# A change to a kernel

A Trainium2 kernel in raw Bass. Each change is traced through the code before it is run; then its result is given, and at the end why.

## The inputs

From the reference program:

~~~python
D_MODEL = 1024
BATCH = 1
SEQ = 512
DEPTH = 1
DEC_BATCH = 8
DEC_SEQ = 8
PAST_LEN = 1024
PAGE_SIZE = 128
MIX_DIM = D_MODEL
ATTN_DIM = MIX_DIM // 2
CONV_CH = MIX_DIM - ATTN_DIM
HEAD_DIM = 64
N_HEADS = ATTN_DIM // HEAD_DIM
N_KV_HEADS = 2
GQA_GROUP = N_HEADS // N_KV_HEADS
KV_DIM = N_KV_HEADS * HEAD_DIM
WINDOW = 128
ATTN_BLOCK = WINDOW
CONV_WIDTH = 31
IN_DIM = ATTN_DIM + 2 * KV_DIM + 2 * CONV_CH
SPLITS = [ATTN_DIM, ATTN_DIM + KV_DIM, ATTN_DIM + 2 * KV_DIM, ATTN_DIM + 2 * KV_DIM + CONV_CH]
PEER_HEADS = 8
N_KEYS = 128
N_EXPERTS = N_KEYS * N_KEYS
PEER_TOPK = 16
PEER_QDIM = 256
PEER_HALF = PEER_QDIM // 2
PEER_CHUNK = 128
EPS = 1e-6
NEG = -1e30
kernel_name = "hymba_swa_sink_conformer_peer_step"
_drawn_inputs = setup_inputs
def setup_inputs(seed: int = 0) -> dict:
    key = jax.random.key(seed)
    ks = jax.random.split(key, 24)
    f32 = jnp.float32
    wbuf = min(WINDOW, PAST_LEN)
    nrm = lambda k, shape, scale: jax.random.normal(k, shape, f32) * scale
    gain = lambda k, shape: 1.0 + 0.02 * jax.random.normal(k, shape, f32)
    return {
        'x_prompt': nrm(ks[0], (BATCH, SEQ, D_MODEL), 1.0),
        'x_sample': nrm(ks[1], (DEC_BATCH, DEC_SEQ, D_MODEL), 1.0),
        'cache_k': nrm(ks[2], (DEPTH, DEC_BATCH, wbuf, N_KV_HEADS, HEAD_DIM), 1.0),
        'cache_v': nrm(ks[3], (DEPTH, DEC_BATCH, wbuf, N_KV_HEADS, HEAD_DIM), 1.0),
        'state_conv': nrm(ks[4], (DEPTH, DEC_BATCH, CONV_WIDTH - 1, CONV_CH), 0.5),
        'norm1_g': gain(ks[5], (DEPTH, D_MODEL)),
        'w_in': nrm(ks[6], (DEPTH, D_MODEL, IN_DIM), D_MODEL ** -0.5),
        'q_norm_g': gain(ks[7], (DEPTH, HEAD_DIM)),
        'k_norm_g': gain(ks[8], (DEPTH, HEAD_DIM)),
        'attn_sinks': nrm(ks[9], (DEPTH, N_HEADS), 0.5),
        'conv_w': nrm(ks[10], (DEPTH, CONV_WIDTH, CONV_CH), CONV_WIDTH ** -0.5),
        'conv_b': nrm(ks[11], (DEPTH, CONV_CH), 0.02),
        'conv_ln_g': gain(ks[12], (DEPTH, CONV_CH)),
        'conv_ln_b': nrm(ks[13], (DEPTH, CONV_CH), 0.02),
        'conv_pw_w': nrm(ks[14], (DEPTH, CONV_CH, CONV_CH), CONV_CH ** -0.5),
        'attn_out_g': gain(ks[15], (DEPTH, ATTN_DIM)),
        'conv_out_g': gain(ks[16], (DEPTH, CONV_CH)),
        'w_out': nrm(ks[17], (DEPTH, MIX_DIM, D_MODEL), MIX_DIM ** -0.5),
        'norm2_g': gain(ks[18], (DEPTH, D_MODEL)),
        'peer_wq': nrm(ks[19], (DEPTH, D_MODEL, PEER_HEADS * PEER_QDIM), D_MODEL ** -0.5),
        'peer_keys': nrm(ks[20], (DEPTH, PEER_HEADS, 2, N_KEYS, PEER_HALF), PEER_HALF ** -0.5),
        'peer_u': nrm(ks[21], (DEPTH, N_EXPERTS, D_MODEL), D_MODEL ** -0.5),
        'peer_v': nrm(ks[22], (DEPTH, N_EXPERTS, D_MODEL), 0.5),
    }
def setup_inputs(seed=0):
    import zlib
    import numpy as np
    out = dict(_drawn_inputs(seed))
    spreads = {}
    factors = {'k_norm_g': 2.861, 'attn_sinks': 3.561, 'conv_ln_b': 2.704}
    for name, (base, spread) in spreads.items():
        noise = np.random.default_rng([zlib.crc32(name.encode()), seed]).standard_normal(out[name].shape)
        drawn = base * np.exp(spread * noise) if base else spread * noise
        out[name] = __import__('jax').numpy.asarray(drawn.astype(out[name].dtype))
    for name, factor in factors.items():
        out[name] = (out[name] * factor).astype(out[name].dtype)
    return out
~~~

## The kernel

This version passes the check below. Parts that the changes do not touch are left out, as marked.

~~~python
import math
from contextlib import ExitStack
import concourse.bass as bass
from concourse import mybir
ALU = mybir.AluOpType
ACT = mybir.ActivationFunctionType
F32 = mybir.dt.float32
F32R = mybir.dt.float32r
I32 = mybir.dt.int32
U32 = mybir.dt.uint32
BF16 = mybir.dt.bfloat16
AX_X = mybir.AxisListType.X
P = 128
D = 1024
DC = D // P
# ... lines 16 to 29 left out
PH = 8
NM = 2 * PH
# ... lines 32 to 35 left out
RING = 4
HALF = T // 2
DT = 384
# ... lines 39 to 82 left out
GELU_IN_V = {13: 1}
A_ORDER = [_m for _i in range(PH) for _m in (_i, _i + PH)]
def row_of(r, u, v):
    table, r = (u, r) if r < UROW else (v, r - UROW)
    return (0, r, table) if r < NPICK else (1, r - NPICK, table)
COLS = {}
_at = 0
for _n, _w in (("g1", DC), ("g2", DC), ("ga", CC), ("gc", CC), ("qg", 1), ("kg", 1), ("cb", CC), ("lg", CC),
               ("lb", CC), ("cw", CC * TAPS), ("sinkp", NH), ("sinks", 1), ("iota", NKEY)):
    COLS[_n] = _at
    _at += _w
NCOL = _at
BLOCKS = ["K", "Q0", "Q1", "Q2", "Q3", "V"]
for _c in range(CC):
    BLOCKS += [f"val{_c}", f"gate{_c}"]
ROW_WO = len(BLOCKS) + 2
BLOCKS += ["woa0", "woa1", "pw0", "pw1"] + [f"woa{_m}" for _m in range(2, DC)] + [f"wob{_m}" for _m in range(DC)]
BLOCKS += [f"wqb{_m}" for _m in range(9)] + ["pwb0", "pwb1", "wqb9", "wqb10"]
BLOCKS += [f"wo{_m}" for _m in range(DC)] + [f"wqb{_m}" for _m in range(11, NM)] + [f"wqa{_m}" for _m in A_ORDER]
def block_row(n):
    name = BLOCKS[n]
    if name[:2] == "wo":
        return ROW_WO + int(name[-1])
    if name[:2] == "pw":
        return ROW_WO - 2 + int(name[-1])
    return ROW_WO + DC + int(name[3:]) if name[:2] == "wq" else n
def block_use(n):
    name = BLOCKS[n]
    if name[:3] == "val":
        return f"glu{2 * int(name[3:])}"
# ... lines 113 to 118 stand in the diff
def psum_plan():
    plan = [("ms1", 6, 7), ("K", 0, 1), ("Q0", 2, 3), ("Kn", 6, 7), ("Q1", 4, 5), ("Q0n", 6, 7), ("Q2", 0, 1),
            ("Q1n", 6, 7), ("Q3", 2, 3), ("Q2n", 6, 7), ("V", 4, 5), ("Q3n", 6, 7)]
    plan += [("glu0", 0, 1), ("S0", 4, 5)]
    for u in range(CC):
        plan += [(f"glu{2 * u + 1}", 2, 3), (f"PT{u}", 6, 7), (f"S{u + 1}", 4, 5)]
        plan += [(f"glu{2 * u + 2}", 0, 1) if u < CC - 1 else ("taps", 0, 1), (f"O{u}", 6)]
    plan += [("PT4", 6, 7), ("S5", 4, 5), ("O4", 6), ("PT5", 6, 7), ("O5", 6)]
    plan += [("mean", 2), ("msA", 4), ("var", 3), ("woa0", 0), ("woa1", 1), ("pw0", 5), ("pw1", 6), ("pw2", 7), ("pw3", 2)]
    plan += [("woa2", 3), ("woa3", 0), ("msC", 4), ("woa4", 1), ("woa5", 5), ("woa6", 6), ("woa7", 7)]
    plan += [(f"wob{m}", (2, 3, 0, 1, 5, 2, 3, 5)[m]) for m in range(DC)]
    query = [(f"wqb{m}", 6 + m % 2) for m in range(NM)]
    score = [(f"scb{m}", 6 + m % 2 if m < 3 else 1 if m < 7 else 4 if m < 10 else 0) for m in range(NM - 1)]
    score += [(f"scb{NM - 1}", 7)]
    plan += [("ms2", 4), ("S6", 0, 1), query[0], query[1], score[0], ("SS", 2, 3), ("PT6", 4, 5), ("S7", 0, 1), query[2], score[1]]
    plan += [("O6", 5), query[3], score[2], ("PT7", 4, 5), query[4], score[3], ("O7", 5), ("meanb", 4)]
    plan += [query[5], score[4], ("PTS", 2, 3), query[6], score[5], ("varb", 5), ("OS", 4), query[7], score[6]]
    plan += [query[8], score[7], ("msAb", 0), ("pwb0", 1), ("pwb1", 2), ("pwb2", 3), ("pwb3", 5), query[9], score[8], ("msCb", 0)]
    plan += [query[10], score[9]] + [(f"wo{m}", (1, 2, 3, 5)[m % 4]) for m in range(DC)] + [("ms2b", 4)]
    for m in range(11, NM):
        plan += [query[m], score[m - 1]]
    for k, m in enumerate(A_ORDER):
        plan += [(f"wqa{m}", k % 2), (f"sca{A_ORDER[k - 1]}", 2 + (k - 1) % 2) if k else score[NM - 1]]
    plan += [(f"sca{A_ORDER[-1]}", 3)]
    plan += [(f"xt{TA}", 0, 1), (f"xt{TB}", 0, 1)]
    plan += [(f"tr{t}", t) for t in range(DTI)] + [(f"ht{TA}", 4, 5), (f"ht{TB}", 2, 3)]
    return plan
def hymba_peer(nc, xT_d, wblk_d, cols_d, maskp_d, masks_d, ident_d, ckT_d, cv_d, state_d, keysT_d, u_d, v_d, uT_d,
               gm_d, y_d, pk_d, pv_d, pc_d, sk_d, sv_d, sc_d):
    use = {}
    held = {}
    after = {}
# ... lines 151 to 156 left out
        after[name] = [n for n in {last[b]: 0 for b in banks} if n]
        for b in banks:
            last[b] = name
    with ExitStack() as ctx:
        def sb(name, shape, dt=F32):
            return ctx.enter_context(nc.sbuf_tensor(name, shape, dt))[:]
        def sem(name):
            return ctx.enter_context(nc.semaphore(name))
        ps = [ctx.enter_context(nc.psum_tensor(f"ps{i}", [P, 1024], F32)) for i in range(4)]
        hT = sb("hT", [P, DC, T])
        with ExitStack() as gemms:
            def eb(name, shape, dt=F32):
                return gemms.enter_context(nc.sbuf_tensor(name, shape, dt))[:]
            xn = eb("xn", [P, DC, T])
            wring = eb("wring", [P, RING, D])
            q2T = eb("q2T", [P, 2, T])
            keysT = eb("keysT", [P, NM, NKEY])
        with ExitStack() as gates:
            def gb(name, shape, dt=F32):
                return gates.enter_context(nc.sbuf_tensor(name, shape, dt))[:]
# ... lines 177 to 180 left out
        with ExitStack() as picking:
            picking.enter_context(nc.sbuf_tensor("until_gates", [P, 9 * D], F32))
# ... lines 183 to 194 left out
        with ExitStack() as mixer:
            def mb(name, shape, dt=F32):
                return mixer.enter_context(nc.sbuf_tensor(name, shape, dt))[:]
# ... lines 198 to 205 left out
        with ExitStack() as u_tiles:
            xh = u_tiles.enter_context(nc.sbuf_tensor("xh", [P, DC, DT], F32R))[:]
            xl = u_tiles.enter_context(nc.sbuf_tensor("xl", [P, DC, DT], F32R))[:]
        Gl_even = sb("Gl_even", [P, NBLK, JG, TBLK])
        gest = sb("gest", [P, 2, 2 * DT])
        hi = sb("hi", [P, 2, D], F32R)
        lo = sb("lo", [P, 2, D], F32R)
# ... lines 213 to 218 left out
        tsv = sb("tsv", [P, len(TILES), NM, TOPK])
        tsi = sb("tsi", [P, len(TILES), NM, TOPK], U32)
        with ExitStack() as late:
            def lb(name, shape, dt=F32):
                return late.enter_context(nc.sbuf_tensor(name, shape, dt))[:]
# ... lines 224 to 248 left out
        with ExitStack() as routing:
            def rb(name, shape, dt=F32):
                return routing.enter_context(nc.sbuf_tensor(name, shape, dt))[:]
# ... lines 252 to 264 left out
        def high_of(s):
            if s < U_GATE and s % 3 == 2:
                return hi_third
            return hi[:, (s % 3 if s < U_GATE else s % 2), :]
# ... lines 269 to 281 left out
        w_in = [sem(f"w_landed{i}") for i in range(RING)]
# ... lines 283 to 289 left out
        s_rs = sem("rstd_ready")
        s_xn = sem("xn_ready")
        s_xg = sem("x_times_gain_ready")
        s_kc = sem("k_chunk_used")
        s_kr = sem("k_scaled")
        s_sqk = sem("sq_qk_ready")
        s_qk = sem("qk_ready")
        s_v = sem("v_ready")
        s_sig = sem("sigmoid_ready")
        s_glu = sem("glu_ready")
        s_stpad = sem("state_landed")
        s_pz = sem("pad_zeroed")
        s_conv_a = sem("conv_group_a")
        s_conv_b = sem("conv_group_b")
        s_tap = sem("tap_weights_ready")
        s_nm = sem("negmax_ready")
        s_ex = sem("exp_ready")
        s_p = sem("probs_ready")
        s_pt = sem("probsT_ready")
        s_at = sem("attn_out_ready")
        s_sqa = sem("sqA_ready")
        s_dm = sem("centred_ready")
        s_sqc = sem("sq_centred_ready")
        s_ln = sem("ln_ready")
        s_sw = sem("swish_ready")
        s_craw = sem("conv_raw_ready")
        s_sqcr = sem("sq_conv_raw_ready")
        s_mg = sem("merged_ready")
        s_h = sem("h_ready")
        s_sqh = sem("sqh_ready")
# ... lines 320 to 325 stand in the diff
        s_xl = sem("xl_ready")
        s_kf = sem("keys_as_floats")
        s_kx = sem("keys_expanded")
        s_kt3 = sem("picksT_ready")
        g_in = [sem(f"row_landed{i}") for i in range(SLOTS)]
        g_used = sem("row_used")
        s_hu2 = sem("hu_done")
        s_gel = sem("gelu_rows_ready")
        s_ab = sem("onehots_ready")
        s_ag = sem("gates_applied")
        s_gmm = sem("gate_batch_built")
        s_gev = sem("gate_batch_copied")
        s_gst = [sem(f"gate_block_stored{i}") for i in range(2)]
        r_in = [sem(f"raw_landed{i}") for i in range(RAWS)]
        s_hi = sem("hi_ready")
        s_lo = sem("lo_ready")
        s_hud = sem("hu_dense_ready")
        s_ge = sem("gelu_dense_ready")
        s_ges = [sem(f"gelu_stored{i}") for i in range(2)]
        e_in = [sem(f"gelu_landed{i}") for i in range(EP)]
        s_gk = sem("last_gates_copied")
        s_gl = [sem(f"gates_landed{i}") for i in range(2)]
        s_mu = sem("act_dense_ready")
        s_ah = sem("ah_ready")
        s_al = sem("al_ready")
        s_vd = sem("v_tile_used")
        s_yd = sem("y_dense_copied")
        s_hr = sem("residual_transposed")
        s_hk = sem("residual_kept")
        s_ad = sem("act_chain")
# ... lines 356 to 365 left out
        def _(sp):
# ... lines 367 to 380 left out
            def load_block(n):
                if n >= RING:
                    pair, done = use[block_use(n - RING)]
                    sp.wait_ge(R[pair], done)
                if BLOCKS[n][:3] in ("woa", "wob"):
                    cut = (D // 2) * (BLOCKS[n][2] == "b")
                    sp.dma_start(wring[:, n % RING, 0:D // 2],
                                 wblk_d[block_row(n)][:, cut:cut + D // 2]).then_inc(w_in[n % RING], 16)
                else:
                    sp.dma_start(wring[:, n % RING, :], wblk_d[block_row(n)]).then_inc(w_in[n % RING], 16)
# ... lines 391 to 421 left out
            for n in range(len(BLOCKS)):
# ... lines 423 to 431 left out
                if BLOCKS[n] == "pw0":
                    small_outputs()
                if BLOCKS[n] == "wo4":
# ... lines 435 to 455 left out
            for n in range(NKEY):
# ... lines 457 to 464 left out
                if n % JG in GL_TILES and n // JG + 1 < NG:
                    load_gates(n // JG + 1, 2 * GL_TILES.index(n % JG))
# ... lines 467 to 481 left out
        def _(pe):
            nblk = [0]
            def take(name):
                for earlier in after[name]:
                    bank, n = use[earlier]
                    pe.wait_ge(F[bank], n)
                return region(name), R[use[name][0]]
            def gemm(name, rhs, kc=DC, cut=0, last=True, made=None, base=0):
                out, ready = take(name)
                n = nblk[0]
                if cut == 0:
                    pe.wait_ge(w_in[n % RING], 16 * (n // RING + 1))
                for k in range(kc):
                    if made is not None:
                        pe.wait_ge(made, base + k + 1)
                    w = wring[:, n % RING, (cut + k) * P:(cut + k + 1) * P]
# ... lines 498 to 501 left out
                if last:
                    nblk[0] += 1
            def group_gemm(name, src, kc, cut=0, last=True, made=None, base=0):
                out, ready = take(name)
                n = nblk[0]
                if cut == 0:
                    pe.wait_ge(w_in[n % RING], 16 * (n // RING + 1))
                for k in range(kc):
# ... lines 510 to 512 left out
                    mm = nc.tensor.matmul(out[:, 0:rhs.shape[1]], wring[:, n % RING, (cut + k) * P:(cut + k + 1) * P],
                                          rhs, start=(k == 0), stop=(k == kc - 1))
                mm.then_inc(ready, 1)
                if last:
                    nblk[0] += 1
            def means(name, ones, src, n, made):
                out, ready = take(name)
# ... lines 520 to 525 left out
            def group_means(name, src, n, made=None, base=0):
                out, ready = take(name)
# ... lines 528 to 538 left out
            out, ready = take("K")
            pe.wait_ge(w_in[0], 16)
            for k in range(DC):
                pe.wait_ge(s_xg, k + 1)
                w = wring[:, 0, k * P:(k + 1) * P]
# ... lines 544 to 547 left out
            nblk[0] += 1
# ... lines 549 to 553 left out
            out, ready = take("V")
            n = nblk[0]
            pe.wait_ge(w_in[n % RING], 16 * (n // RING + 1))
            for t, (t0, w) in enumerate(TILES):
                for k in range(DC):
                    mm = nc.tensor.matmul(out[0:w, t * P:(t + 1) * P], xn[:, k, t0:t0 + w],
                                          wring[:, n % RING, k * P:(k + 1) * P], start=(k == 0), stop=(k == DC - 1))
            mm.then_inc(ready, 1)
            nblk[0] += 1
            norm_qk(4)
            def conv_taps(i):
                c = CC - 1
                if i == 0:
                    take("taps")
# ... lines 568 to 578 left out
            def unit_scores(u):
                t, g = u // 2, u % 2
                rows = slice(g * HD, (g + 1) * HD)
                k0 = 0 if t else WIN
                out, ready = take(f"S{u}")
# ... lines 584 to 588 left out
            def unit_transposes(u):
                k0 = 0 if u // 2 else WIN
                pe.wait_ge(s_p, u + 1)
                out, ready = take(f"PT{u}")
# ... lines 593 to 597 left out
            def unit_values(u):
                t, g = u // 2, u % 2
                rows = slice(g * HD, (g + 1) * HD)
                k0 = 0 if t else WIN
                pe.wait_ge(s_pt, u + 1)
                out, ready = take(f"O{u}")
# ... lines 604 to 640 left out
            group_means("mean", lambda k: cacc[:, k, :], CC, s_conv_a)
            group_means("var", conv_a, CC, s_sqc)
            group_gemm("woa0", attn_a, CC, made=s_mg)
            group_gemm("woa1", attn_a, CC)
            for m in range(CC):
                group_gemm(f"pw{m}", lambda k: cacc[:, k, :], CC, cut=(m % 2) * CC, last=(m % 2 == 1), made=s_sw)
            group_gemm("woa2", attn_a, CC)
            group_gemm("woa3", attn_a, CC)
            group_means("msC", conv_a, CC, s_sqcr)
            for m in range(4, DC):
                group_gemm(f"woa{m}", attn_a, CC)
            group_gemm("wob0", conv_a, CC, made=s_mg, base=CC)
            group_gemm("wob1", conv_a, CC)
            def square_mean(name, m, base, t0, w):
                if m == 0:
                    take(name)
                out, ready = region(name), R[use[name][0]]
                pe.wait_ge(s_sqh, base + m + 1)
                mm = nc.tensor.matmul(out[:, 0:w], on1024[:, :], xn[:, m, t0:t0 + w], start=(m == 0), stop=(m == DC - 1))
                if m == DC - 1:
                    mm.then_inc(ready, 1)
            def summed_mean(name, ones, src, n):
                out, ready = take(name)
                pe.wait_ge(s_sum, n)
                nc.tensor.matmul(out[:, 0:src.shape[1]], ones[:, :], src, start=True, stop=True).then_inc(ready, 1)
            for m in range(DC - 1):
                square_mean("ms2", m, 0, 0, DT)
                if m + 2 < DC:
                    group_gemm(f"wob{m + 2}", conv_a, CC)
            pe.wait_ge(s_cache, 48)
# ... lines 671 to 676 stand in the diff
                nblk[0] += 1
                pe.wait_ge(w_in[n % RING], 16 * (n // RING + 1))
                for k in range(DC):
                    if name in ("wqb0", "wqa0"):
                        pe.wait_ge(s_xn2, (t0 > 0) * DC + k + 1)
                    mm = nc.tensor.matmul(out[:, 0:w], wring[:, n % RING, k * P:(k + 1) * P], xn[:, k, t0:t0 + w],
                                          start=(k == 0), stop=(k == DC - 1))
                mm.then_inc(ready, 1)
            def scores(kind, m, tiles):
                pair, n = use[f"wq{kind}{m}"]
                pe.wait_ge(F[pair], n)
                out, ready = take(f"sc{kind}{m}")
                for i, t in enumerate(tiles):
                    t0, w = TILES[t]
                    mm = nc.tensor.matmul(out[0:w, i * P:(i + 1) * P], q2T[:, m % 2, t0:t0 + w], keysT[:, m, :],
                                          start=True, stop=True)
                mm.then_inc(ready, 1)
            def scores_a(k):
                m = A_ORDER[k]
                bank, n = use[f"wqa{m}"]
                pe.wait_ge(F[bank], n)
                out, ready = take(f"sca{m}")
                rows = slice(k % 2 * NS, (k % 2 + 1) * NS)
                nc.tensor.matmul(out[:, 0:P], q2T[:, k % 2, DT:SEQ], keysT[:, m, :], start=True, stop=True)
                nc.tensor.matmul(out[rows, P:2 * P], q2T[:, k % 2, SEQ:T], keysT[:, m, :], start=True,
                                 stop=True).then_inc(ready, 1)
            def token_rows(name, t, src, copies=1):
                t0, w = TILES[t]
                out, ready = take(name)
                for i in range(copies):
# ... lines 707 to 713 left out
            def dense_u(n):
# ... lines 715 to 718 left out
                for c in range(DC):
                    w = slice(c * P, (c + 1) * P)
                    for k, (a, b) in enumerate(((high_of(n), xh), (high_of(n), xl), (lo[:, n % 2, :], xh))):
                        mm = nc.tensor.matmul(out, a[:, w], b[:, c, :], start=(c == 0 and k == 0),
                                              stop=(c == DC - 1 and k == 2))
                mm.then_inc(s_hud, 1)
            def sample_scores():
                out, ready = take("SS")
                for b in range(NDB):
                    for g in range(NKV):
                        grp, slot = b // 2, (b % 2) * 2 + g
                        rows = slice(g * HD, (g + 1) * HD)
                        o = out[slot * 32:slot * 32 + 32, (grp // 2) * 512 + (grp % 2) * 192:]
                        q = qS[rows, b * 32:(b + 1) * 32]
                        nc.tensor.matmul(o[:, 0:WIN], q, ckT[rows, b, :], start=True, stop=True)
                        mm = nc.tensor.matmul(o[:, WIN:WIN + NS], q, kT[rows, SEQ:T], start=True, stop=True)
                mm.then_inc(ready, 1)
            def sample_transposes():
                pe.wait_ge(s_p, 9)
                out, ready = take("PTS")
                for grp in range(4):
                    nc.tensor.transpose(out[:, grp * P:(grp + 1) * P], Pb[:, grp * 192:grp * 192 + WIN], ident[:, :])
                    mm = nc.tensor.transpose(out[0:NS, 512 + grp * P:512 + (grp + 1) * P],
                                             Pb[:, grp * 192 + WIN:(grp + 1) * 192], ident[:, :])
                mm.then_inc(ready, 1)
            def sample_values():
                pe.wait_ge(s_pt, 9)
                out, ready = take("OS")
                for b in range(NDB):
                    c = slice(b * 2 * 32, (b + 1) * 2 * 32)
                    nc.tensor.matmul(out[:, c], cv[:, b, :], PTb[:, c], start=(b == 0), stop=False, skip_group_check=True)
                nc.tensor.matmul(out[:, 0:512], vtok[0:NS, 4, :], PTb[0:NS, 512:1024], start=False, stop=True,
                                 skip_group_check=True).then_inc(ready, 1)
# ... lines 752 to 758 stand in the diff
            block_b(0)
            block_b(1)
            unit_transposes(6)
            unit_scores(7)
            block_b(2)
            unit_values(6)
            block_b(3)
            unit_transposes(7)
            block_b(4)
            unit_values(7)
            summed_mean("meanb", on512, rsb[:, 0, :], 1)
            block_b(5)
            sample_transposes()
            block_b(6)
            summed_mean("varb", on512, mgb[:, CC, :], 2)
            sample_values()
            block_b(7)
            block_b(8)
            summed_mean("msAb", on512, mgb[:, 0, :], 3)
            for m in range(CC):
                group_gemm(f"pwb{m}", lambda k: caccb[:, k, :], CC, cut=(m % 2) * CC, last=(m % 2 == 1), made=s_sw, base=CC)
            block_b(9)
            summed_mean("msCb", on512, mgb[:, CC, :], 4)
            block_b(10)
            for m in range(DC):
                group_gemm(f"wo{m}", lambda k: mgb[:, k, :], DC, made=None if m else s_mg, base=DC)
            block_b(11)
            summed_mean("ms2b", on1024, xn[:, 0, DT:T], 5)
            for m in range(12, NM):
                block_b(m)
            for k, m in enumerate(A_ORDER):
                queries(f"wqa{m}", DT, GT)
                if k:
                    scores_a(k - 1)
                else:
                    scores("b", NM - 1, range(DTI))
            scores_a(NM - 1)
            pe.wait_ge(s_xl, DC)
            for m in (NM - 2, NM - 1):
# ... lines 798 to 805 left out
            for t in range(DTI):
                pe.wait_ge(s_top, 2 * (t + 3))
                out, ready = take(f"tr{t}")
# ... lines 809 to 838 left out
            for n in range(NKEY):
                pe.wait_ge(s_lo, NKEY + n + 1)
                pe.wait_ge(s_al, n + 1)
                for t in range(DTI):
                    w = slice(t * P, (t + 1) * P)
                    if n == 0:
                        pe.wait_ge(s_hk, t + 1)
                    for k, (a, b) in enumerate(((ah, hi), (ah, lo), (al, hi))):
# ... lines 847 to 853 left out
        def _(act):
# ... lines 855 to 879 left out
            for i, name in enumerate(["K", "Q0", "Q1", "Q2", "Q3"]):
                for j in range(8 * i, min(8 * i + 8, TAPS)):
                    nc.scalar.activation(taps[:, j, :], ident[:, :], ACT.Copy,
# ... lines 883 to 892 left out
            nc.scalar.activation(vtok[:, 0:4, :], p[:, 0:512].rearrange("p (a b) -> p a b", a=4), ACT.Copy).then_inc(s_v, 1)
            nc.scalar.activation(vtok[0:NS, 4, :], p[0:NS, 512:640], ACT.Copy).then_inc(s_v, 1)
# ... lines 895 to 905 left out
            def unit_transposed(u):
# ... lines 907 to 915 left out
                nc.scalar.activation(o, v, ACT.Copy).then_inc(s_pt, 1)
# ... lines 917 to 939 left out
            def pointwise_out(name, copy, square, w, base):
                for c in range(CC):
                    p = ready(f"{name}{c}")[:, 0:w]
                    nc.scalar.activation(copy(c), p, ACT.Copy).then_inc(s_craw, 1)
# ... lines 944 to 950 left out
            def high(s):
                act.wait_ge(r_in[s % RAWS], 16 * (s // RAWS + 1))
                nc.scalar.activation(high_of(s), raw[:, s % RAWS, :], ACT.Copy).then_inc(s_hi, 1)
# ... lines 954 to 966 left out
            for m in range(DC):
                act.wait_ge(s_xn2, m + 1)
                nc.scalar.activation(xh[:, m, :], xn[:, m, 0:DT], ACT.Copy).then_inc(s_xh, 1)
            def query_out(name, m, t0, w, before):
# ... lines 971 to 974 left out
                nc.scalar.activation(q2T[:, m % 2, t0:t0 + w], p[:, 0:w], ACT.Copy).then_inc(F[use[name][0]], 1)
            def score_out(m):
# ... lines 977 to 979 left out
                nc.scalar.activation(sm[:, m % 2, :, :], p[:, 0:DT].rearrange("p (a b) -> p a b", a=DTI),
                                     ACT.Copy).then_inc(F[use[f"scb{m}"][0]], 1)
            def score_out_a(k):
                name = f"sca{A_ORDER[k]}"
                rows = slice(k % 2 * NS, (k % 2 + 1) * NS)
                p = ready(name)
                act.wait_ge(s_l1, NM + k - 1)
                nc.scalar.activation(sm[:, k % 2, 0, :], p[:, 0:P], ACT.Copy)
                nc.scalar.activation(sm[rows, k // 2 % 2, 1, :], p[rows, P:2 * P], ACT.Copy).then_inc(F[use[name][0]], 1)
            def token_rows(name, t, dst, copies=1):
                w = TILES[t][1] * copies
                p = ready(name)
                nc.scalar.activation(dst[0:w, t - TA, :], p[0:w, :], ACT.Copy).then_inc(F[use[name][0]], 1)
            def expand_keys(t):
                act.wait_ge(s_kf, RANKED.index(t) + 1)
                n = 2 * heads(t) * TOPK
                nc.scalar.activation(first(keyx, "l k", l=n, k=TOPK),
                                     keyf[:, 0:n].unsqueeze(2).broadcast_to([P, n, TOPK]), ACT.Copy).then_inc(s_kx, 1)
            def gate_exp(t):
                act.wait_ge(s_top, 2 * RANKED.index(t) + 1)
                g = ijg[:, t, 2, 0:heads(t) * TOPK]
                nc.scalar.activation(g, g, ACT.Exp).then_inc(s_ex, 1)
            def step(n):
                act.wait_ge(s_hud, n + 1)
                k = n // 2
                if k >= 2 and n % 2 == 0:
                    act.wait_ge(s_ges[k % 2], 16 * (k // 2))
                nc.scalar.activation(gest[:, k % 2, (n % 2) * DT:(n % 2 + 1) * DT],
                                     ps[3][:, (n % 2) * 512:(n % 2) * 512 + DT], ACT.Gelu).then_inc(s_ge, 1)
                if n + 3 < U_GATE:
                    high(n + 3)
                elif n + 2 >= U_GATE:
                    high(n + 2)
                if n in EXP_AFTER:
                    gate_exp(EXP_AFTER[n])
                if n in KEYS_AFTER:
                    expand_keys(KEYS_AFTER[n])
            def gelu_rows(t):
                act.wait_ge(s_hu2, t + 1)
                v = hu[:, t, 0:NPICK // (t + 1)]
                nc.scalar.activation(v, v, ACT.Gelu).then_inc(s_gel, 1)
            def sample_transposed():
                p = ready("PTS")
                bank, n = use["O7"]
                act.wait_ge(R[bank], n)
                link(nc.scalar.activation(PTb[:, 0:512], p[:, 0:512], ACT.Copy))
                nc.scalar.activation(PTb[0:NS, 512:1024], p[0:NS, 512:1024], ACT.Copy).then_inc(s_pt, 1)
                act.wait_ge(s_pt, 9)
                act.sem_inc(F[use["PTS"][0]], 1)
            def block_b(m):
# ... lines 1030 to 1035 stand in the diff
            unit_transposed(6)
            unit_exps(7)
            block_b(2)
            block_b(3)
            unit_transposed(7)
            exps(8, 4, lambda j: Pb[:, j * 192:(j + 1) * 192], None, 0)
            block_b(4)
            squares(lambda c: mgb[:, CC + c, :], lambda c: caccb[:, c, :], s_dm, CC, s_sqc)
            block_b(5)
            sample_transposed()
            block_b(6)
            root("varb", rsb[:, 1, :], GT)
            swish(lambda c: caccb[:, c, :], CC)
            act.wait_ge(s_at, 9)
            for c in range(CC):
                nc.scalar.activation(mgb[:, c, :], ATb[:, c, :], ACT.Square).then_inc(s_sqa, 1)
            block_b(7)
            block_b(8)
            root("msAb", rsb[:, 0, :], GT)
            act.wait_ge(s_mg, DC + CC)
            pointwise_out("pwb", lambda c: ATb[:, c, :], lambda c: mgb[:, CC + c, :], GT, CC)
            block_b(9)
# ... lines 1058 to 1063 stand in the diff
            for m in range(12, NM):
                block_b(m)
            for k, m in enumerate(A_ORDER):
                query_out(f"wqa{m}", k, DT, GT, f"sca{A_ORDER[k - 2]}" if k >= 2 else None)
                if k:
                    score_out_a(k - 1)
                else:
                    score_out(NM - 1)
                if k in (NM - 8, NM - 6):
                    high((k - (NM - 8)) // 2)
            score_out_a(NM - 1)
            high(2)
            for n in range(U_TOP):
                step(n)
                if n in ROWS_AFTER:
                    token_rows(f"xt{ROWS_AFTER[n]}", ROWS_AFTER[n], xtok, P // TILES[ROWS_AFTER[n]][1])
            for n in range(U_TOP, U_GATE):
                step(n)
            for t in range(DTI):
                p = ready(f"tr{t}")
                nc.scalar.activation(kT3[:, :, t * P:(t + 1) * P], p[:, 0:3 * P].rearrange("p (a b) -> p a b", a=3),
                                     ACT.Copy).then_inc(s_kt3, 1)
                act.wait_ge(s_kt3, t + 1)
                act.sem_inc(F[use[f"tr{t}"][0]], 1)
            for t in (TA, TB):
                token_rows(f"ht{t}", t, acc)
            def apply_gates(b):
                act.wait_ge(s_ab, 2 * b + 1)
                for t in range(BATCH):
                    tok = b * BATCH + t
                    ins = nc.scalar.activation(A[:, b % ABUF, t, :], A[:, b % ABUF, t, :], ACT.Copy,
                                               scale=kT3[:, 2, tok:tok + 1])
                ins.then_inc(s_ag, 1)
            def keep_gates(i):
                act.wait_ge(s_gev, (i + 1) * (TBLK // BATCH))
                nc.scalar.activation(Gl_b[:, i - NBLK // 2], Gs[:, i % 2, NKEY - JG:NKEY, :], ACT.Copy).then_inc(s_gk, 1)
# ... lines 1100 to 1102 left out
            for b in range(NBAT):
# ... lines 1104 to 1113 left out
                nc.scalar.activation(dst, src, ACT.Copy).then_inc(s_gev, 1)
# ... lines 1115 to 1124 left out
            for t in range(DTI):
                act.wait_ge(s_hr, t + 1)
                nc.scalar.activation(hT[:, :, t * P:(t + 1) * P], ps[t][:, :].rearrange("p (c d) -> p c d", c=DC),
                                     ACT.Copy).then_inc(s_hk, 1)
            keep_gates(NBLK - 1)
            def act_high(n):
                act.wait_ge(s_mu, n + 1)
                nc.scalar.activation(ah[:, n % 2, :], mt[:, n % 2, :], ACT.Copy).then_inc(s_ah, 1)
# ... lines 1133 to 1144 left out
        def _(pool):
# ... lines 1146 to 1151 left out
            for n, (part, value) in enumerate(((on1024[:, :], 1.0 / D), (on512[:, :], 1.0 / (CC * P)),
# ... lines 1153 to 1181 left out
        def _(dve):
# ... lines 1183 to 1212 left out
            for i, (name, nm) in enumerate([("K", "Kn"), ("Q0", "Q0n"), ("Q1", "Q1n"), ("Q2", "Q2n"), ("Q3", "Q3n")]):
# ... lines 1214 to 1220 left out
            def softmax_max(u, S, n, sink):
                link(nc.vector.tensor_reduce(st[:, 0, 0:n], S, AX_X, ALU.max))
                link(nc.vector.tensor_tensor(st[:, 0, 0:n], st[:, 0, 0:n], sink, ALU.max))
                link(nc.vector.tensor_tensor(st[:, 3, 0:n], sink, st[:, 0, 0:n], ALU.subtract))
# ... lines 1225 to 1282 left out
            def unit_out(u):
                t, g = u // 2, u % 2
                p = ready(f"O{u}")
                rows = slice(g * HD, (g + 1) * HD)
# ... lines 1287 to 1337 left out
            def centred(name, dst, base):
                p = ready(name)
                for c in range(CC):
                    d = dst(c)
                    nc.vector.tensor_tensor(d, d, p[:, 0:d.shape[1]], ALU.subtract).then_inc(s_dm, 1)
# ... lines 1343 to 1365 left out
            def x_low(c):
                dve.wait_ge(s_xh, c + 1)
                nc.vector.tensor_tensor(xl[:, c, :], xn[:, c, 0:DT], xh[:, c, :].bitcast(F32),
                                        ALU.subtract).then_inc(s_xl, 1)
            def low(s):
# ... lines 1371 to 1373 left out
                nc.vector.tensor_tensor(lo[:, s % 2, :], raw[:, s % RAWS, :], high_of(s).bitcast(F32),
                                        ALU.subtract).then_inc(s_lo, 1)
            centred("mean", lambda c: cacc[:, c, :], 0)
            rstd("msA", rs[:, 0, 0:DT])
            merged(lambda c: mg[:, c, 0:DT], lambda c: AT[:, c, :], "ga", rs[:, 0, 0:DT])
            rstd("var", rs[:, 1, 0:DT])
            normed(lambda c: cacc[:, c, :], rs[:, 1, 0:DT], 0)
            for i in range(5, 10):
                conv_b(i)
            attn_added(0)
            attn_added(1)
            conv_b(10)
            conv_b(11)
            attn_added(2)
            rstd("msC", rs[:, 1, 0:DT])
            dve.wait_ge(s_craw, CC)
            merged(lambda c: mg[:, CC + c, 0:DT], lambda c: AT[:, c, :], "gc", rs[:, 1, 0:DT])
            conv_b(12)
            conv_b(13)
            for m in range(3, DC):
                attn_added(m)
            for m in range(DC):
                bank, n = use[f"woa{m}"]
                dve.wait_ge(F[bank], n)
                h_added("wob", m, 0, 0, DT)
                conv_b(14 + m)
            rstd("ms2", rs[:, 0, 0:DT])
            for c in range(DC):
                second_norm(c, 0, DT, rs[:, 0, 0:DT])
            def rank(s, v, x):
                link(nc.vector.max(v[:, 0:8], s))
                link(nc.vector.max_index(x[:, 0:8], v[:, 0:8], s))
# ... lines 1406 to 1413 stand in the diff
                        rank(sm[:, m % 2, t, :], tsv[:, t, m, :], tsi[:, t, m, :])
                    dve.sem_inc(s_l1, 1)
            def ranks_a(k):
                m = A_ORDER[k]
                bank, n = use[f"sca{m}"]
                dve.wait_ge(F[bank], n)
                rank(sm[:, k % 2, 0, :], tsv[:, TA, m, :], tsi[:, TA, m, :])
                if k % 2:
                    rank(sm[:, k // 2 % 2, 1, :], tsv[:, TB, k // 2, :], tsi[:, TB, k // 2, :])
                dve.sem_inc(s_l1, 1)
            def picks(t, lows, rows=()):
                n = RANKED.index(t)
                H = heads(t)
                lists = 2 * H
                lows = list(lows)
                rows = list(rows)
                share = len(lows), len(rows)
                def pause():
                    if lows:
                        low(lows.pop(0))
                    while rows and len(rows) * share[0] > len(lows) * share[1]:
                        row(rows.pop(0))
                keys = first(keyf, "a h k", a=2, h=H, k=TOPK)
                nc.vector.tensor_copy(keys, tsi[:, t, 0:lists].rearrange("p (h a) k -> p a h k", a=2)).then_inc(s_kf, 1)
                v4 = tsv[:, t, 0:lists].rearrange("p (h a) k -> p h a k", a=2)
                sums_ = first(cand, "h c", h=H, c=NCAND)
                best, place = first(bv, "h k", h=H, k=TOPK), first(bi, "h k", h=H, k=TOPK)
                at = 0
                for a0, a1, nb in CUTS:
                    part = [P, H, a1 - a0, nb]
                    ins = nc.vector.tensor_tensor(
# ... lines 1445 to 1454 left out
                for a, step in enumerate(steps):
# ... lines 1456 to 1462 left out
                nc.vector.tensor_tensor(g3, best, best[:, :, 0:1].broadcast_to([P, H, TOPK]),
                                        ALU.subtract).then_inc(s_top, 1)
# ... lines 1465 to 1468 left out
                link(nc.vector.tensor_scalar(band, band, 1, 0, ALU.subtract, ALU.max))
# ... lines 1470 to 1526 left out
                                                   in1=acc[:, t, :], op0=ALU.mult, op1=ALU.add).then_inc(g_used, 1)
                if r == NPICK - 1 or r == UROW - 1:
                    dve.wait_ge(g_used, r + 1)
                    dve.sem_inc(s_hu2, 1)
            def activations(t, n):
                dve.wait_ge(s_gel, t + 1)
                link(nc.vector.tensor_tensor(hu[:, t, 0:n], hu[:, t, 0:n], ijg[:, TA + t, 2, 0:n], ALU.mult))
            unit_max(6)
            conv_b(22)
            conv_b(23)
            unit_div(6)
            unit_max(7)
            ranks_b(0)
            unit_div(7)
            unit_out(6)
            ranks_b(1)
            ranks_b(2)
            p = ready("SS")
            bank, n = use["PT7"]
            dve.wait_ge(R[bank], n)
            S = Pb[:, 0:768].rearrange("p (j k) -> p j k", j=4)
            bank, n = use["SS"]
            for half in range(2):
                ins = nc.vector.scalar_tensor_tensor(
                    out=S[:, 2 * half:2 * half + 2, :],
                    in0=p[:, half * 512:half * 512 + 384].rearrange("p (j k) -> p j k", j=2), scalar=HD ** -0.5,
                    in1=masks[:, 2 * half:2 * half + 2, :], op0=ALU.mult, op1=ALU.add)
            ins.then_inc(F[bank], 1)
            dve.wait_ge(F[bank], n)
            softmax_max(8, S, 4, col("sinks").broadcast_to([P, 4]))
            softmax_div(8, S, 4, WIN + NS)
# ... lines 1558 to 1563 stand in the diff
            for g in range(NKV):
                rows = slice(g * HD, (g + 1) * HD)
                ins = nc.vector.tensor_copy(
                    ATb[rows, :, P:GT].rearrange("p j (b s) -> p b j s", b=NDB),
                    p[rows, 0:512].rearrange("p (b g j s) -> p b g j s", b=NDB, g=NKV, j=GQ)[:, :, g])
            ins.then_inc(s_at, 1)
            dve.wait_ge(s_at, 9)
            dve.sem_inc(F[use["OS"][0]], 1)
            ranks_b(6)
# ... lines 1573 to 1580 stand in the diff
            ranks_b(8)
            for m in range(4):
                h_added("wo", m, DC, DT, GT)
            ranks_b(9)
            for m in range(4, DC):
                h_added("wo", m, DC, DT, GT)
            ranks_b(10)
            rstd("ms2b", rsb[:, 0, :])
            for c in range(DC):
                second_norm(c, DT, GT, rsb[:, 0, :])
            ranks_b(*range(11, NM))
            for k in range(NM):
                ranks_a(k)
                if k in (NM - 6, NM - 4):
                    low((k - (NM - 6)) // 2)
            link(nc.vector.memset(c15[:, :], 15))
            link(nc.vector.tensor_copy(iotax, cols[:, COLS["iota"]:COLS["iota"] + TOPK].unsqueeze(2).broadcast_to(
                [P, TOPK, TOPK])))
            low(2)
            picks(TA, range(3, 11))
            picks(TB, range(11, U_TOP + 1), range(ROWS_TB))
            for t in range(DTI):
                u0 = U_TOP + U_PICK * t + 1
                picks(t, range(u0, u0 + U_PICK), range(ROWS_TB + ROWS_PICK * t, ROWS_TB + ROWS_PICK * (t + 1)))
            iota = cols[:, COLS["iota"]:COLS["iota"] + NKEY]
            dve.wait_ge(s_kt3, DTI)
            link(nc.vector.memset(acc[NS:P, 1, :], 0.0))
            for t in (TA, TB):
                pair, n = use[f"ht{t}"]
                dve.wait_ge(F[pair], n)
# ... lines 1611 to 1631 left out
            for n in range(NKEY):
# ... lines 1633 to 1661 left out
                nc.vector.tensor_tensor(al[:, n % 2, :], mt[:, n % 2, :], ah[:, n % 2, :].bitcast(F32),
                                        ALU.subtract).then_inc(s_al, 1)
# ... lines 1664 to 1680 left out
def kernel(**inputs):
# ... lines 1682 to 1688 left out
    w_in, w_out, pw, wq = i["w_in"][0], i["w_out"][0], i["conv_pw_w"][0], i["peer_wq"][0]
    feat = np.array([[(g * GQ + j) * HD + d for g in range(NKV) for d in range(HD)] for j in range(GQ)])
    blocks = [w_in[:, 512:640]] + [w_in[:, feat[j]] for j in range(GQ)] + [w_in[:, 640:768]]
    for c in range(CC):
        blocks += [w_in[:, 768 + c * P:768 + (c + 1) * P], w_in[:, 1280 + c * P:1280 + (c + 1) * P]]
# ... lines 1694 to 1698 left out
    blocks += [chunked(wq[:, m * P:(m + 1) * P]).reshape(P, D) for m in range(NM)]
# ... lines 1700 to 1718 left out
    arrays = {
        "xT": chunked(x.T), "wblk": np.stack(blocks), "cols": np.concatenate(cols, 1), "maskp": maskp, "masks": masks,
        "ident": np.eye(P, dtype=np.float32), "ckT": ck.transpose(2, 0, 1), "cv": cv.transpose(1, 0, 2),
        "state": chunked(state), "keysT": i["peer_keys"][0].reshape(NM, NKEY, P).transpose(2, 0, 1),
# ... lines 1723 to 1739 left out
~~~

## The check

Each version is built for the chip and then run in the instruction-level simulator with its race detector on. The run must end, and the outputs must be finite and agree with the reference within bounds. A version can fail by a data race, a semaphore race, a deadlock, NaN or inf, wrong values, a read of memory that it has not written, or a refusal by the build. The simulator fills memory that was never written with NaN and refuses most reads of bytes that still belong to an earlier tile.

## Change 1, to the kernel above

~~~diff
--- before.py
+++ after.py
@@ -113,6 +113,7 @@
     if name[:4] == "gate":
         return f"glu{2 * int(name[4:]) + 1}"
     return {"pw0": "pw1", "pw1": "pw3", "pwb0": "pwb1", "pwb1": "pwb3"}.get(name, name)
+SPLIT = (8, 9, 10, 12, 13, 14, 15)
 CONV_AT = [0, 1, 2, 3, 4, 6, 8]
 TAPS_AT = [0, 4, 8, 12, 16, 20, 24, 28, TAPS]
 TILES = [(0, 128), (128, 128), (256, 128), (384, 128), (512, 64)]
@@ -320,6 +321,8 @@
         s_xn2 = sem("xn2_ready")
         s_top = sem("topk_ready")
         s_l1 = sem("keys_ranked")
+        s_wh = sem("query_weights_high")
+        s_wl = sem("query_weights_low")
         s_mv = sem("tileB_moved")
         s_up = sem("tileB_upper_ready")
         s_xh = sem("xh_ready")
@@ -671,6 +674,18 @@
             pe.wait_ge(s_qk, 7)
             unit_scores(6)
             square_mean("ms2", DC - 1, 0, 0, DT)
+            def split_queries(m):
+                i = SPLIT.index(m)
+                out, ready = take(f"wqb{m}")
+                nblk[0] += 1
+                pe.wait_ge(s_xl, DC)
+                pe.wait_ge(s_wl, i + 1)
+                for k in range(DC):
+                    w = slice(k * P, (k + 1) * P)
+                    for j, (a, b) in enumerate(((hi, xh), (hi, xl), (lo, xh))):
+                        mm = nc.tensor.matmul(out[:, 0:DT], a[:, i % 2, w], b[:, k, :], start=(k == 0 and j == 0),
+                                              stop=(k == DC - 1 and j == 2))
+                mm.then_inc(ready, 1)
             def queries(name, t0, w):
                 out, ready = take(name)
                 n = nblk[0]
@@ -752,7 +767,10 @@
             def conv_b(k):
                 return mgb[:, CC + k, :]
             def block_b(m):
-                queries(f"wqb{m}", 0, DT)
+                if m in SPLIT:
+                    split_queries(m)
+                else:
+                    queries(f"wqb{m}", 0, DT)
                 if m:
                     scores("b", m - 1, range(DTI))
             sample_scores()
@@ -1030,6 +1048,12 @@
                 query_out(f"wqb{m}", m, 0, DT, f"scb{m - 2}" if m >= 2 else None)
                 if m:
                     score_out(m - 1)
+                if m + 2 in SPLIT and m != 10:
+                    weights_high(m + 2)
+            def weights_high(m):
+                n = BLOCKS.index(f"wqb{m}")
+                act.wait_ge(w_in[n % RING], 16 * (n // RING + 1))
+                nc.scalar.activation(hi[:, SPLIT.index(m) % 2, :], wring[:, n % RING, :], ACT.Copy).then_inc(s_wh, 1)
             unit_exps(6)
             block_b(0)
             block_b(1)
@@ -1058,6 +1082,7 @@
             root("msCb", rsb[:, 1, :], GT)
             block_b(10)
             h_squares(0, DC, DC, DT, GT)
+            weights_high(12)
             block_b(11)
             act.wait_ge(s_mg, DC + 2 * CC)
             root("ms2b", rsb[:, 0, :], GT)
@@ -1406,8 +1431,15 @@
                 link(nc.vector.match_replace(s, v[:, 0:8], s, LOW))
                 link(nc.vector.max(v[:, 8:16], s))
                 link(nc.vector.max_index(x[:, 8:16], v[:, 8:16], s))
+            def weights_low(m):
+                n, i = BLOCKS.index(f"wqb{m}"), SPLIT.index(m)
+                dve.wait_ge(s_wh, i + 1)
+                nc.vector.tensor_tensor(lo[:, i % 2, :], wring[:, n % RING, :], hi[:, i % 2, :].bitcast(F32),
+                                        ALU.subtract).then_inc(s_wl, 1)
             def ranks_b(*ms):
                 for m in ms:
+                    if m + 2 in SPLIT:
+                        weights_low(m + 2)
                     bank, n = use[f"scb{m}"]
                     dve.wait_ge(F[bank], n)
                     for t in range(DTI):
@@ -1558,6 +1590,8 @@
             unit_out(7)
             centred("meanb", lambda c: caccb[:, c, :], CC)
             ranks_b(3, 4, 5)
+            for c in range(DC):
+                x_low(c)
             rstd("varb", rsb[:, 1, :])
             normed(lambda c: caccb[:, c, :], rsb[:, 1, :], CC)
             p = ready("OS")
@@ -1573,8 +1607,6 @@
             rstd("msAb", rsb[:, 0, :])
             merged(lambda c: mgb[:, c, :], lambda c: ATb[:, c, :], "ga", rsb[:, 0, :])
             ranks_b(7)
-            for c in range(DC):
-                x_low(c)
             rstd("msCb", rsb[:, 1, :])
             dve.wait_ge(s_craw, 2 * CC)
             merged(lambda c: mgb[:, CC + c, :], lambda c: ATb[:, c, :], "gc", rsb[:, 1, :])
~~~

### Trace

1. The hunks, in order.
 - `SPLIT = (8, 9, 10, 12, 13, 14, 15)`: seven query blocks, index i = 0..6.
 - `s_wh`, `s_wl`: two new semaphores.
 - PE `split_queries(m)`: reads `hi`, `lo` (slot i % 2), `xh`, `xl`; writes PSUM region `wqb{m}`; advances `nblk`.
 - PE `block_b`: chooses split or plain.
 - ACT `block_b` tail, `weights_high`: reads `wring`, writes `hi`, increments `s_wh`.
 - ACT `weights_high(12)` after `h_squares(0, DC, DC, DT, GT)`.
 - DVE `weights_low` at the head of a `ranks_b` trip: reads `wring` and `hi`, writes `lo`, increments `s_wl`.
 - DVE `x_low` for 8 chunks moves from after `ranks_b(7)` to after `ranks_b(3, 4, 5)`.

2. Operands. `hi`, `lo`, `xh`, `xl` are all declared F32R, and `wring` is F32. In a split matmul the stationary operand is `a[:, i % 2, w]`, [128, 128], and the moving one is `b[:, k, :]`, [128, 384]. The output `out[:, 0:DT]` is 384 fp32, or 1536 bytes, inside a 2 KiB bank; the Trainium skill caps one matmul output at one bank. The plan gives `wqb{m}` bank `6 + m % 2`. There are 24 matmuls, with start only at k = 0, j = 0 and stop only at k = 7, j = 2: one group in one bank, so one start. `weights_low` has two SBUF inputs, both from partition 0, hence the same quadrant. These operands are legal.

3. Index alignment. The ACT tail fires for m + 2 in SPLIT with m != 10: m = 6, 7, 8 give blocks 8, 9, 10; m = 11, 12, 13 give 13, 14, 15. The explicit call gives 12 between blocks 10 and 11. The order is 8, 9, 10, 12, 13, 14, 15, so `s_wh` counts 1..7 match i + 1. DVE fires in `ranks_b` trips 6, 7, 8, 10, 11, 12, 13: the same order, with `s_wl` 1..7. Trip 9 would give 11, which is not in SPLIT. PE waits `s_wl >= i + 1`. The counts agree.

4. Does anything refill the weight slot too early? `load_block(n)` waits `R[pair]` for `block_use(n - RING)`, the completion of the wqb group. That group waits `pe.wait_ge(s_wl, i + 1)`, DVE's subtraction waits `s_wh`, and ACT's copy waits `w_in`. Both reads of the slot therefore precede the R increment. The next +16 on the same `w_in` is ordered behind ACT's wait by the same chain, so PE dropping its own `w_in` wait loses nothing. `nblk[0] += 1` keeps later block numbers right.

5. Reuse of `hi` and `lo`.
 - i = 2 (block 10) writes slot 0 after ACT `query_out` of wqb8, which waits for the PE group i = 0.
 - i = 3 (block 12) writes slot 1 after `block_b(10)`, with wqb9 already waited.
 - i = 4 (block 13) is inside `block_b(11)`, with wqb10 waited in `block_b(10)`.
 - i = 5 (block 14) is inside `block_b(12)`, after wqb12's output.
 - i = 6 (block 15) is inside `block_b(13)`, after wqb13's output.
 DVE's write of `lo` follows `s_wh` and inherits each wait. `high(0)` runs in the A loop at k = 8, after ACT evacuated wqb15; DVE's `low(0)` follows all of `ranks_b`, whose scb15 wait follows wqb15. Both are ordered.

6. Could the new waits close a cycle? First trip: PE at block 8 needs `s_xl` 8 and `s_wl` 1. `x_low` waits only on `s_xh`, copied by ACT before block 0. `s_wl` 1 needs DVE in `ranks_b(6)`, after varb and OS; PE issues both before block 7. ACT's `weights_high(8)` precedes `root("varb")` and needs the load of wqb8, four blocks after wqb4, which is already consumed. It closes.

7. Middle trips. Writing i0 for the index of wqb0, wqb9 is i0+11 and wqb10 i0+12. ACT's wait for wqb9 in `block_b(7)` needs wqb7 used, which `query_out` has just seen. The wait for wqb10 in `block_b(8)` needs wqb8 used: also seen. PE block 9 needs `s_wl` 2, issued at the start of `ranks_b(7)` after msAb; PE issues msAb before block 9, and ACT roots it after `block_b(8)`. PE block 10 needs `s_wl` 3 at `ranks_b(8)`, after msCb; PE issues msCb before block 10, and ACT roots it after `block_b(9)`.

8. Block 12 is the awkward one. Its load index i0+22 waits for wo5 (i0+18). If `weights_high(12)` sat in `block_b(10)`, ACT would wait there for wo5; the call sits after `h_squares` instead, which consume the finished wo outputs. DVE does `h_added` for m = 4..7 before `ranks_b(10)`, so h becomes ready without `s_wh` 4. `weights_low(12)` then runs before DVE waits for scb10, which ACT produces in `block_b(11)`. It closes on the printed lines. What SP does around `wo4` is left out.

9. Last trips. PE 13 needs `s_wl` 5 at the head of trip 11. PE 14 needs 6 at trip 12, after rank 11, whose scores ACT copies in `block_b(12)`. PE 15 needs 7 at trip 13, after rank 12, copied in `block_b(13)`; `s_wh` 7 is raised at that block's end, and wqb15's load waits only for wqb11. `score_out(m)` waits for its slot through `s_l1`, whose increments keep their order. No cycle.

10. `x_low` moved. It reads `xn[:, c, 0:DT]` and `xh`; `xh` is copied under `s_xn2`. The later b-half work targets columns `DT:T`, so the source columns stay stable. PE waits `s_xl` before reading `xl`, and through `s_xl` it is ordered after `s_xh`. Both are written before the first read.

11. Do `xl`, `hi` or `lo` share bytes with a mixer tensor still in use? `u_tiles` opens after `mixer` closes, so overlap is plausible. `x_low` now precedes OS, and `sample_values` still reads `cv`, `PTb` and `vtok`; `weights_high(8)` can also run before it. The mixer list, lines 198 to 205, is left out, as is the `late` list. A first-half-only mixer would be dead by now: `xh` is already written before block 0. A `vtok` placed there would be a race. The printed lines cannot decide it.

12. Values. w·x becomes hi·xh + hi·xl + lo·xh, dropping only lo·xl, the same three terms as `dense_u`. The dropped term is a product of two rounding residues, so a changed ranking is possible only at near ties. A space sum is unnecessary, as no buffer is added.

13. Weighing. The handshake counts, slot reuse and waits all close. The riskiest new access is the early write of `hi`; its reuse closes through `query_out`'s wait and `pe.wait_ge(s_wl, i + 1)`. What remains is an unseen overlap with mixer buffers, which would show as a data race. The forecast is a pass.

Verdict before the run: it passes the check (chance of passing: 70 in 100).

### Result

The version passed the check. It also gave the right result on a Trainium2 chip.

## Why change 1 passed

A near version deadlocked:

~~~text
DeadlockException: Deadlock detected!
simulate(): machine quiescent with 47 timeline(s) still parked — deadlock:
  core 0 I-11930: parked on SemWait { wait: SyncWait { sync_type: semaphore, id: 163, ant_name: Some("sqh_ready"), wait_mode: sem_ge_imm, wait_value: Some(10), wait_reg: None }, receive_overhead_ns: 35 }
  core 0 I-14640: parked on SemWait { wait: SyncWait { sync_type: semaphore, id: 133, ant_name: Some("root_ready"), wait_mode: sem_ge_imm, wait_value: Some(13), wait_reg: None }, receive_overhead_ns: 11 }
[cut]
~~~

From that version to this one (the hunks that bear on the fault; 3 others are left out):

~~~diff
--- before.py
+++ after.py
@@ -114,5 +114,5 @@
         return f"glu{2 * int(name[4:]) + 1}"
     return {"pw0": "pw1", "pw1": "pw3", "pwb0": "pwb1", "pwb1": "pwb3"}.get(name, name)
-SPLIT = 8
+SPLIT = (8, 9, 10, 12, 13, 14, 15)
 CONV_AT = [0, 1, 2, 3, 4, 6, 8]
 TAPS_AT = [0, 4, 8, 12, 16, 20, 24, 28, TAPS]
@@ -1048,10 +1049,10 @@
                 if m:
                     score_out(m - 1)
-                if SPLIT <= m + 2 < NM:
+                if m + 2 in SPLIT and m != 10:
                     weights_high(m + 2)
             def weights_high(m):
                 n = BLOCKS.index(f"wqb{m}")
                 act.wait_ge(w_in[n % RING], 16 * (n // RING + 1))
-                nc.scalar.activation(hi[:, m % 2, :], wring[:, n % RING, :], ACT.Copy).then_inc(s_wh, 1)
+                nc.scalar.activation(hi[:, SPLIT.index(m) % 2, :], wring[:, n % RING, :], ACT.Copy).then_inc(s_wh, 1)
             unit_exps(6)
             block_b(0)
@@ -1082,4 +1083,5 @@
             block_b(10)
             h_squares(0, DC, DC, DT, GT)
+            weights_high(12)
             block_b(11)
             act.wait_ge(s_mg, DC + 2 * CC)
~~~

The easiest place to break is ACT's wait for a weight block whose ring slot is still due to a `wo` block. `load_block(n)` first waits for the use of block n − RING. Writing i0 for wqb0, wqb11 is i0+21 and waits for wo4 (i0+17).

With `SPLIT = 8`, the test `SPLIT <= m + 2 < NM` is true at m = 9. ACT then calls `weights_high(11)` at the end of `block_b(9)`, ahead of `root("msCb", rsb[:, 1, :], GT)`. wo4 comes after wo0, whose `made` wait on `s_mg` needs the merge behind DVE's `rstd("msCb", rsb[:, 1, :])`. So ACT waits for the load, the load for wo4, and DVE for ACT's root: a cycle. The message's `root_ready` 13 is likely that msCb wait, and `sqh_ready` 10 likely something downstream of the squares ACT never reaches; the message names neither engine.

The tuple `SPLIT = (8, 9, 10, 12, 13, 14, 15)` with `if m + 2 in SPLIT and m != 10:` removes block 11's ACT wait; PE reads it straight from `wring`. Block 12 (behind wo5) is copied after `h_squares(0, DC, DC, DT, GT)`, when wo5 is finished. The rule comes from the code: an in-order engine must not wait for a load whose slot release depends on its own later instruction. The run on the chip also gave the right result.

The trace in hindsight. The forecast was right. Step 3 decided it: 11 has no split. Step 3 noted "11, which is not in SPLIT" but never asked why; block 11 waits for wo4, and its wait in `block_b(9)` is the near version's cycle. Step 13 ranked the early write of `hi` as riskiest, so the load order of step 8 was found but under-weighed. Step 8's blocking hazard for block 12 concerns a wait for wo5; no run shows that placement deadlocking: the near version has it too, but ACT stops before it, at block 11. Step 11 rested on left-out lines (the mixer's allocations); the pass finds no such race. Step 8's left-out SP lines around `wo4` are settled likewise.

To carry over. When an engine gains a wait on a ring-loaded block, find the block RING places earlier, trace what its use needs, and check that none of it stands later on the waiting engine's own queue. A gap in an index list is worth that same trace.
